# A change to a kernel

A Trainium2 kernel in Tile for eight cores. Each change is traced through the code before it is run; then its result is given, and at the end why.

## The inputs

From the reference program:

~~~python
D_MODEL = 1024
BATCH = 1
SEQ = 512
DEPTH = 1
CHUNK = 64
HEAD_DIM = 64
H_SB = 8
H_CH = 8
W_SB = H_SB * HEAD_DIM
W_CH = H_CH * HEAD_DIM
MIX_WIDTH = W_SB + W_CH
LOOKBACK = 8
BAND = (LOOKBACK + 1) * CHUNK
REL_CLIP = 128
Q_BLOCK = 128
D_FF = 2816
PLE_DIM = 256
EPS = 1e-6
NEG_INF = -1e30
kernel_name = "hybrid_stickbreak_chunkattn_macaron_block"
_drawn_inputs = setup_float32
def setup_float32(seed: int = 0) -> dict:
    key = jax.random.key(0)
    ks = jax.random.split(key, 24)
    f32 = jnp.float32
    def w(k, shape, fan_in):
        return jax.random.normal(k, shape, f32) * (fan_in ** -0.5)
    def gain(k, n):
        return 1.0 + 0.05 * jax.random.normal(k, (DEPTH, n), f32)
    return {
        "x": jax.random.normal(ks[0], (BATCH, SEQ, D_MODEL), f32),
        "p": jax.random.normal(ks[1], (DEPTH, BATCH, SEQ, PLE_DIM), f32),
        "g_ffn1_pre": gain(ks[2], D_MODEL),
        "g_ffn1_post": gain(ks[3], D_MODEL),
        "w_ffn1_gate": w(ks[4], (DEPTH, D_MODEL, D_FF), D_MODEL),
        "w_ffn1_up": w(ks[5], (DEPTH, D_MODEL, D_FF), D_MODEL),
        "w_ffn1_down": w(ks[6], (DEPTH, D_FF, D_MODEL), D_FF),
        "g_mix_pre": gain(ks[7], D_MODEL),
        "g_mix_post": gain(ks[8], D_MODEL),
        "w_in": w(ks[9], (DEPTH, D_MODEL, 3 * MIX_WIDTH), D_MODEL),
        "g_out_sb": gain(ks[10], W_SB),
        "g_out_ch": gain(ks[11], W_CH),
        "rel_bias": 0.02 * jax.random.normal(ks[12], (DEPTH, H_CH, 2 * REL_CLIP + 1), f32),
        "w_out": w(ks[13], (DEPTH, MIX_WIDTH, D_MODEL), MIX_WIDTH),
        "g_ffn2_pre": gain(ks[14], D_MODEL),
        "g_ffn2_post": gain(ks[15], D_MODEL),
        "w_ffn2_gate": w(ks[16], (DEPTH, D_MODEL, D_FF), D_MODEL),
        "w_ffn2_up": w(ks[17], (DEPTH, D_MODEL, D_FF), D_MODEL),
        "w_ffn2_down": w(ks[18], (DEPTH, D_FF, D_MODEL), D_FF),
        "w_ple_proj": w(ks[19], (DEPTH, PLE_DIM, D_MODEL), PLE_DIM),
        "w_ple_gate": w(ks[20], (DEPTH, D_MODEL, D_MODEL), D_MODEL),
        "g_ple_post": gain(ks[21], D_MODEL),
    }
def setup_float32(seed=0):
    import zlib
    import numpy as np
    out = dict(_drawn_inputs(seed))
    spreads = {}
    factors = {'rel_bias': 8.0, 'g_ffn2_pre': 2.837, 'g_ffn2_post': 4.064, 'g_ple_post': 2.999}
    for name, (base, spread) in spreads.items():
        noise = np.random.default_rng([zlib.crc32(name.encode()), seed]).standard_normal(out[name].shape)
        drawn = base * np.exp(spread * noise) if base else spread * noise
        out[name] = __import__('jax').numpy.asarray(drawn.astype(out[name].dtype))
    for name, factor in factors.items():
        out[name] = (out[name] * factor).astype(out[name].dtype)
    return out
def setup_inputs():
    return {k: jnp.asarray(v).astype(jnp.bfloat16) for k, v in setup_float32(0).items()}
~~~

## The kernel

This version passes the check below.

~~~python
import numpy as np
import ml_dtypes
import concourse.bass as bass
from concourse import mybir
BF = mybir.dt.bfloat16
F32 = mybir.dt.float32
A = mybir.ActivationFunctionType
OP = mybir.AluOpType
AX = mybir.AxisListType
ET = mybir.EngineType
ALL8 = ("core_a", "core_b", "hbm")
GROUPS = [list(range(8))]
EPS = 1e-6
NEG = -1e30
def input_shard_spec():
    return {
        "w_ffn1_gate": (None, None, ALL8),
        "w_ffn1_up": (None, None, ALL8),
        "w_ffn1_down": (None, ALL8, None),
        "w_ffn2_gate": (None, None, ALL8),
        "w_ffn2_up": (None, None, ALL8),
        "w_ffn2_down": (None, ALL8, None),
        "rel_bias": (None, ALL8, None),
    }
def _consts():
    p = np.arange(128)
    ident = (p[:, None] == p[None, :]).astype(np.float32)
    sel = np.zeros((128, 2, 32), np.float32)
    for m in range(2):
        for q in range(128):
            sel[q, m, m * 16 + q % 16] = 1.0
    negl = -(p[:, None] >= p[None, :]).astype(np.float32)
    negones = -np.ones((128, 128), np.float32)
    maskneg = np.where(p[:, None] >= p[None, :], NEG, 0.0).astype(np.float32)
    anti = ident[:, ::-1].copy()
    blk2 = (p[:, None] // 64 == np.arange(2)[None, :]).astype(np.float32) / 512.0
    onehot = (p[:, None] == p[None, :] // 32).astype(np.float32)
    late = np.concatenate([sel.reshape(128, 64), negl, negones, maskneg, anti, blk2, onehot], axis=1)
    quad = (p[:, None] % 32 == p[None, :] % 32).astype(np.float32) / 1024.0
    return ident.astype(ml_dtypes.bfloat16), late.astype(ml_dtypes.bfloat16), quad
def kernel(tc, ins, outs):
    nc = tc.nc
    early_np, late_np, quad_np = _consts()
    early_d = nc.inline_tensor(early_np, name="kearly")
    late_d = nc.inline_tensor(late_np, name="klate")
    quad_d = nc.inline_tensor(quad_np, name="kquad")
    brow_d = nc.dram_tensor("bias_row", [1, 640], BF, kind="Internal")
    x = ins["x"][0]
    PE = nc.tensor
    DV = nc.vector
    AC = nc.scalar
    GP = nc.gpsimd
    SP = nc.sync
    def mm(out, lhsT, rhs, start, stop, free=False):
        return PE.matmul(out, lhsT=lhsT, rhs=rhs, start=start, stop=stop, skip_group_check=free)
    with tc.sbuf_pool(name="sb", bufs=1) as sb, tc.sbuf_pool(name="wk", bufs=2) as wk, \
            tc.psum_pool(name="ps", bufs=8) as ps, \
            tc.manual_schedule(engines={ET.PE, ET.Activation, ET.DVE, ET.Pool}):
        def bank(shape=(128, 512), dt=F32):
            return ps.tile(list(shape), dt, name="bank", tag="bank")
        def gate_on(dma, inst):
            tc.add_manual_dep(
                dma.ins, inst.ins.name,
                mybir.DependencyInfo(mybir.DependencyClass.Sync, mybir.DependencyReason.DATA),
                reason="weights after",
            )
        recv = {f: [sb.tile([128, 1024], BF, name=f"recv{f}{m}") for m in range(4)] for f in (1, 2)}
        ua = {f: [[sb.tile([128, 8, 4, 32], BF, name=f"ua{f}{T}{kh}") for kh in range(2)] for T in range(2)] for f in (1, 2)}
        oa = [sb.tile([128, 8, 32], BF, name=f"oa{T}") for T in range(2)]
        og_ = [sb.tile([128, 8, 256], BF, name=f"oall{T}") for T in range(2)]
        shared = [t[:] for f in (1, 2) for t in recv[f]] + [t[:] for f in (1, 2) for l in ua[f] for t in l]
        shared += [t[:] for t in oa] + [t[:] for t in og_]
        dz = sb.tile([128, 512], BF, name="dz")
        DV.memset(dz[:], 0.0)
        tiny = sb.tile([1, 2], F32, name="tiny")
        DV.memset(tiny[:], 0.0)
        mhalf = sb.tile([128, 2], F32, name="mhalf")
        DV.memset(mhalf[:], -0.5)
        brow = sb.tile([1, 640], BF, name="brow")
        DV.memset(brow[:], 0.0)
        def warm(n):
            b = bank()
            for _ in range(n):
                mm(b[:], dz[:, 0:128], dz[:], True, True)
        def table(func):
            AC.activation(tiny[:, 1:2], tiny[:, 0:1], func)
        xt = [sb.tile([128, 1024], BF, name=f"xt{j}") for j in range(4)]
        xperm = x.rearrange("(H s m a) d -> H m s a d", H=2, s=8, m=2, a=16)
        w1g = sb.tile([128, 8, 352], BF, name="w1g", tag="wgate")
        w1u = sb.tile([128, 8, 352], BF, name="w1u", tag="wup")
        gv = ins["w_ffn1_gate"][0].rearrange("(k p) f -> p k f", p=128)
        uv = ins["w_ffn1_up"][0].rearrange("(k p) f -> p k f", p=128)
        early = sb.tile([128, 128], BF, name="early")
        late = sb.tile([128, 706], BF, name="late")
        gst = sb.tile([8, 128], BF, name="gst")
        gst2 = sb.tile([32, 128], BF, name="gst2")
        def grow(q, dst, n, w):
            return q.dma_start(out=dst, in_=ins[n][0].rearrange("(k p) -> k p", p=w))
        SP.dma_start(out=xt[0][:], in_=xperm[0, 0])
        AC.dma_start(out=early[:], in_=early_d[:, :])
        grow(GP, gst[:], "g_ffn1_pre", 128)
        SP.dma_start(out=xt[1][:], in_=xperm[0, 1])
        table(A.Silu)
        AC.dma_start(out=w1g[:, 0:4, :], in_=gv[:, 0:4, :])
        SP.dma_start(out=w1u[:, 0:4, :], in_=uv[:, 0:4, :])
        for j in (2, 3):
            SP.dma_start(out=xt[j][:], in_=xperm[1, j - 2])
        SP.dma_start(out=w1g[:, 4:8, :], in_=gv[:, 4:8, :])
        SP.dma_start(out=w1u[:, 4:8, :], in_=uv[:, 4:8, :])
        ident = early[:, 0:128]
        sel = late[:, 0:64].rearrange("p (m t) -> p m t", m=2)
        negl = late[:, 64:192]
        negones = late[:, 192:320]
        maskneg = late[:, 320:448]
        anti = late[:, 448:576]
        blk2 = late[:, 576:578]
        onehot = late[0:4, 578:706]
        wd = {f: sb.tile([128, 3, 1024], BF, name=f"w{f}d") for f in (1, 2)}
        def load_down(f, after=None):
            w = ins[f"w_ffn{f}_down"][0]
            ds = [SP.dma_start(out=wd[f][:, 0:2, :], in_=w[0:256, :].rearrange("(k p) d -> p k d", p=128)),
                  SP.dma_start(out=wd[f][0:96, 2, :], in_=w[256:352, :])]
            if after is not None:
                for d in ds:
                    gate_on(d, after)
        load_down(1)
        SP.dma_start(out=late[:], in_=late_d[:, :])
        quad = sb.tile([128, 128], F32, name="quad")
        SP.dma_start(out=quad[:], in_=quad_d[:, :])
        gpost = {}
        pid = SP.partition_id()
        xrow = sb.tile([64, 1024], BF, name="xrow")
        for T in range(2):
            SP.dma_start(out=xrow[32 * T:32 * T + 32, :], in_=x[bass.ds(pid * 32 + 256 * T, 32), :])
        GPOST = ("g_ffn1_post", "g_mix_post", "g_ffn2_post", "g_ple_post")
        grow4 = sb.tile([4, 4, 256], BF, name="grow4")
        for i, n in enumerate(GPOST):
            SP.dma_start(out=grow4[:, i, :], in_=ins[n][0].rearrange("(q c) -> q c", q=4))
        xo = [sb.tile([128, 256], BF, name=f"xo{T}") for T in range(2)]
        gp4 = sb.tile([128, 4, 256], BF, name="gp4")
        gpost = {n: gp4[:, i, :] for i, n in enumerate(GPOST)}
        win = sb.tile([128, 8, 6, 64], BF, name="win")
        wiv = ins["w_in"][0].rearrange("(k p) (b c) -> p k b c", p=128, b=6)
        for b, dst in enumerate((0, 2, 4, 1, 3, 5)):
            SP.dma_start(out=win[:, :, dst, :], in_=wiv[:, :, b, bass.ds(pid * 64, 64)])
        rbrow = sb.tile([1, 257], BF, name="rbrow")
        SP.dma_start(out=rbrow[:], in_=ins["rel_bias"][0])
        winf = win[:].rearrange("p k b d -> p k (b d)")
        ptok = sb.tile([64, 256], BF, name="ptok")
        for T in range(2):
            SP.dma_start(out=ptok[32 * T:32 * T + 32, :], in_=ins["p"][0, 0][bass.ds(pid * 32 + 256 * T, 32), :])
        wo = sb.tile([128, 8, 1024], BF, name="wo")
        wov = ins["w_out"][0].rearrange("(h r d) n -> h d r n", h=2, r=8)
        def load_wo(rh, after):
            for h in range(2):
                gate_on(SP.dma_start(out=wo[64 * h:64 * h + 64, 4 * rh:4 * rh + 4, :], in_=wov[h, :, 4 * rh:4 * rh + 4, :]), after)
        gT = sb.tile([128, 40], F32, name="gT")
        xT = sb.tile([128, 8, 512], BF, name="xT")
        warm(9)
        gps = bank((128, 8), BF)
        PE.transpose(gps[:], gst[:], ident[0:8, 0:8])
        def rs_pow(e, name, n=1):
            r = wk.tile([128, n], F32, name=name)
            GP.tensor_tensor(r[:], e, mhalf[:, 0:n], OP.pow)
            return r
        def stat_tile(j):
            sa = wk.tile([128, 1], F32, name=f"xsa{j}")
            sc = wk.tile([128, 1], F32, name=f"xsc{j}")
            ja = wk.tile([128, 512], BF, name="xja")
            jc = wk.tile([128, 512], BF, name="xjc")
            AC.activation(ja[:], xt[j][:, 0:512], A.Square, accum_out=sa[:])
            DV.scalar_tensor_tensor(jc[:], xt[j][:, 512:1024], 1.0, xt[j][:, 512:1024], OP.mult, OP.mult, accum_out=sc[:])
            e = wk.tile([128, 1], F32, name=f"xe{j}")
            DV.tensor_scalar(e[:], sa[:], sc[:], 1024 * EPS, OP.add, OP.add)
            return rs_pow(e[:], f"xr{j}")
        def diag_tile(j, r):
            dg = wk.tile([128, 128], BF, name=f"xdg{j}")
            DV.tensor_scalar(dg[:], ident, r[:], 32.0, OP.mult, OP.mult)
            return dg
        def turn_tile(j, dg):
            dst = xT[:, :, 128 * j:128 * j + 128]
            for hh in range(2):
                tp = bank((128, 4, 128))
                for k in range(4):
                    kk = 4 * hh + k
                    mm(tp[:, k, :], xt[j][:, 128 * kk:128 * kk + 128], dg[:], True, True)
                if hh == 0:
                    DV.tensor_tensor(dst[:, 0:4, :], tp[:], gT[:, 0:4].unsqueeze(2).to_broadcast([128, 4, 128]), OP.mult)
                else:
                    for k in range(4):
                        AC.activation(dst[:, 4 + k, :], tp[:, k, :], A.Copy, scale=gT[:, 4 + k:5 + k])
        rs = [stat_tile(j) for j in range(2)]
        dgs = [diag_tile(j, rs[j]) for j in range(2)]
        DV.tensor_copy(gT[:, 0:8], gps[:])
        for j in range(2):
            turn_tile(j, dgs[j])
        rs += [stat_tile(j) for j in (2, 3)]
        dgs += [diag_tile(j, rs[j]) for j in (2, 3)]
        for i, n in enumerate(("g_mix_pre", "g_ffn2_pre")):
            grow(GP, gst2[8 * i:8 * i + 8, :], n, 128)
        grow(GP, gst2[16:24, 0:64], "g_out_sb", 64)
        grow(GP, gst2[16:24, 64:128], "g_out_ch", 64)
        grow(GP, gst2[24:32, :], "g_ffn2_post", 128)
        MT = ((0, 128), (128, 128), (256, 96))
        hid = {f: sb.tile([128, 3, 512], BF, name=f"hid{f}", tag="hid") for f in (1, 2)}
        part = [sb.tile([128, 1024], BF, name=f"part{m}", tag=f"part{m}") for m in range(4)]
        gate = {}
        with tc.collective(replica_groups=GROUPS, shared_outs=shared, sems=24) as cc:
            sems = iter(cc.sems)
            def send(dst, src, **pat):
                s = next(sems)
                inc = cc.remote_dma_broadcast_einops(dst, src, remote_sem=s, **pat)
                return s, inc
            def land(token, dst):
                cc.wait_inc(token[0], token[1], acquire=[dst])
            def ffn_up(f, T, rhs_of, wg, wu, mid=None):
                bs = [bank() for _ in MT]
                def evac(m):
                    cn = MT[m][1]
                    s = wk.tile([128, 256], BF, name="silu")
                    AC.activation(s[0:cn, :], bs[m][0:cn, 0:256], A.Silu)
                    dst, a, b = hid[f][0:cn, m, 256 * T:256 * T + 256], s[0:cn, :], bs[m][0:cn, 256:512]
                    if f == 2:
                        dst = dst.rearrange("p (mm s a) -> p s mm a", mm=2, s=8)
                        a, b = (z.rearrange("p (s mm a) -> p s mm a", mm=2, s=8) for z in (a, b))
                    DV.tensor_tensor(dst, a, b, OP.mult)
                order = [(k, m) for k in range(4) for m in range(3)] + [(k, m) for m in range(3) for k in range(4, 8)]
                for n, (k, m) in enumerate(order):
                    c0, cn = MT[m]
                    for g, w in enumerate((wg, wu)):
                        i = mm(bs[m][0:cn, 256 * g:256 * g + 256], w[:, k, c0:c0 + cn], rhs_of(k),
                               k == 0 and g == 0, k == 7, free=True)
                        gate.setdefault((f, T, n // 3), i)
                    if k == 7:
                        evac(m)
                    if (n + 1) / 3 in (mid or {}):
                        for fn in mid[(n + 1) / 3]:
                            fn()
            def ffn_down(f, m, split, mid=None):
                bks = [bank(), bank()]
                def part_mm(h, ks):
                    for k in ks:
                        c0, cn = MT[k]
                        i = mm(bks[h][:], hid[f][0:cn, k, 128 * m:128 * m + 128], wd[f][0:cn, k, 512 * h:512 * h + 512],
                               k == 0, k == 2)
                        gate.setdefault((f, "down", m), i)
                fresh = m % 2 == 0
                if fresh:
                    part_mm(0, (0, 1))
                    part_mm(1, (0, 1))
                for h in range(2):
                    b = bks[h]
                    part_mm(h, (2,) if fresh else (0, 1, 2))
                    c = slice(512 * h, 512 * h + 512)
                    if h == 0:
                        DV.tensor_copy(part[m][:, c], b[:])
                    else:
                        AC.activation(part[m][:, c], b[:], A.Copy)
                    for fn in (mid or {}).get(h, ()):
                        fn()
                    if split or h == 1:
                        c = c if split else slice(0, 1024)
                        land(send(recv[f][m][:, c], part[m][:, c], rearrange="R (S a) c -> S (R a) c"), recv[f][m][:, c])
            def sumsq(src, name, scale=1.0, out=None):
                s = out if out is not None else wk.tile([128, 1], F32, name=name)[:]
                junk = wk.tile([128, 256], BF, name="rjunk")
                AC.activation(junk[:], src, A.Square, scale=scale, accum_out=s)
                return s
            def fold(f, T, cb):
                for j in range(2):
                    for q in range(4):
                        mm(cb[32 * q:32 * q + 32, 0:256], sel[:, j, :], recv[f][2 * T + j][:, 256 * q:256 * q + 256],
                           j == 0, j == 1, free=True)
            def chain(T, src, gp, resid, nm, weight, ssx, hold, first=None):
                if first is not None:
                    first()
                n = 1 if ssx is None else 4
                st = wk.tile([128, 4], F32, name="st4")
                if ssx is not None:
                    DV.tensor_scalar(st[:, 3:4], ssx, 256 * EPS, None, OP.add)
                sumsq(src, "", 1.0 / weight, out=st[:, 0:1])
                t = wk.tile([128, 256], F32, name="pn_t")
                DV.tensor_tensor(t[:], src, gp, OP.mult)
                if ssx is not None:
                    sumsq(t[:], "", out=st[:, 1:2])
                    junk2 = wk.tile([128, 256], BF, name="rjunk3")
                    DV.scalar_tensor_tensor(junk2[:], t[:], 2.0, resid, OP.mult, OP.mult, accum_out=st[:, 2:3])
                yield
                kb = bank((128, 8))
                mm(kb[:, 0:n], quad[:], st[:, 0:n], True, True, free=True)
                e = wk.tile([128, 1], F32, name="ne")
                DV.tensor_scalar(e[:], kb[:, 0:1], EPS / weight ** 2, None, OP.add)
                r = rs_pow(e[:], "nr")
                h = sb.tile([128, 256], BF, name=f"{nm}{T}")
                hold["h"] = h
                if ssx is None:
                    DV.scalar_tensor_tensor(h[:], t[:], r[:], resid, OP.mult, OP.add)
                    return
                s3 = wk.tile([128, 3], F32, name="s3")
                DV.tensor_copy(s3[:], kb[:, 1:4])
                r2 = wk.tile([128, 1], F32, name="r2")
                DV.reciprocal(r2[:], e[:])
                d3 = wk.tile([128, 1], F32, name="d3")
                DV.tensor_scalar(d3[:], s3[:, 0:1], r2[:], s3[:, 2:3], OP.mult, OP.add)
                yield
                q = wk.tile([128, 1], F32, name="q2")
                DV.tensor_scalar(q[:], s3[:, 1:2], r[:], d3[:], OP.mult, OP.add)
                rr = rs_pow(q[:], "nr2")
                DV.scalar_tensor_tensor(h[:], t[:], r[:], resid, OP.mult, OP.add)
                hold["r"] = rr
                yield
            def turn_h(h, d, cb):
                for j in range(2):
                    mm(cb[:, 256 + 128 * j:384 + 128 * j], h[:, 128 * j:128 * j + 128], d, True, True, free=True)
                return cb[:, 256:512].rearrange("p (j q t) -> p q j t", j=2, q=4)
            def diag(hold):
                hold["d"] = wk.tile([128, 128], BF, name="diag")
                DV.tensor_scalar(hold["d"][:], ident, hold["r"][:], None, OP.mult)
            def gather(f, T, hold, g0):
                pT = turn_h(hold["h"], hold["d"][:], hold["cb"])
                u = sb.tile([128, 4, 2, 32], BF, name=f"u{f}{T}")
                g = gT[:, g0:g0 + 8].rearrange("p (q j) -> p q j", q=4).unsqueeze(3)
                for kh in range(2):
                    qs = slice(2 * kh, 2 * kh + 2)
                    DV.tensor_tensor(u[:, qs], pT[:, qs], g[:, qs].to_broadcast([128, 2, 2, 32]), OP.mult)
                    land(send(ua[f][T][kh][:].rearrange("p r k t -> p r (k t)"),
                              u[:, qs].rearrange("p q j t -> p (q j t)"), repeat="R p f -> S p R f"), ua[f][T][kh][:])
            def hsq(h, name):
                s = sb.tile([128, 1], F32, name=name)
                return sumsq(h[:], "", out=s[:])
            qT = sb.tile([128, 512], BF, name="qT")
            kT = sb.tile([128, 512], BF, name="kT")
            v = sb.tile([128, 4, 128], BF, name="v")
            def qkv(T):
                qb, kb, vb = bank((128, 256)), bank((128, 256)), bank((128, 256))
                c = slice(256 * T, 256 * T + 256)
                def qk(kh):
                    for k in range(4 * kh, 4 * kh + 4):
                        rhs = ua[1][T][kh][:, :, k % 4, :]
                        i = mm(qb[:], winf[:, k, 0:128], rhs, k == 0, k == 7)
                        gate.setdefault(("qkv", T, kh), i)
                        mm(kb[:], winf[:, k, 128:256], rhs, k == 0, k == 7)
                def vv(kh):
                    for k in range(4 * kh, 4 * kh + 4):
                        for r in range(8):
                            p0 = 32 * (r % 4)
                            c0 = 128 * (r // 4)
                            mm(vb[p0:p0 + 32, c0:c0 + 128], ua[1][T][kh][:, r, k % 4, :], winf[:, k, 256:384],
                               k == 0 and r < 4, k == 7, free=True)
                qk(0)
                vv(0)
                yield
                qk(1)
                yield
                AC.activation(qT[:, c], qb[:], A.Copy, scale=0.125)
                DV.tensor_copy(kT[:, c], kb[:])
                yield
                vv(1)
                yield
                DV.tensor_copy(v[:, 2 * T:2 * T + 2, :].rearrange("p a b -> p (a b)"), vb[:])
            btile = sb.tile([128, 512], BF, name="btile")
            class Attention:
                def __init__(self, T):
                    self.T, self.nkt = T, 2 * T + 2
                    self.lo, self.hi = 256 * T, 256 * T + 256
                    self.q0 = {kt: max(self.lo, 128 * kt) for kt in range(self.nkt)}
                    self.qts = (2 * T + 1, 2 * T)
                    self.nmax, self.es, self.P, self.dg, self.pb, self.ptT = {}, {}, {}, {}, {}, {}
                def zreg(self, kt, a=None):
                    a = self.q0[kt] if a is None else a
                    o = 256 * (kt % 2)
                    return self.zb[kt // 2][:, o + a - self.q0[kt]:o + self.hi - self.q0[kt]]
                def sreg(self, t, kt):
                    o = 256 * kt
                    return t[:, o:o + self.hi - self.q0[kt]]
                def width(self, b):
                    return 384 if b == self.T else 512
                def z(self):
                    self.z_sb()
                    self.z_ch()
                def z_sb(self):
                    T, nkt = self.T, self.nkt
                    self.zb = [bank() for _ in range(T + 1)]
                    for kt in reversed(range(nkt)):
                        mm(self.zreg(kt), kT[0:64, 128 * kt:128 * kt + 128], qT[0:64, self.q0[kt]:self.hi],
                           kt % 2 == 1, False, free=True)
                        if kt >= 2 * T:
                            mm(self.zreg(kt)[:, 0:128], ident, maskneg, False, True, free=True)
                def z_ch(self):
                    T, qts = self.T, self.qts
                    if T == 0:
                        c = bank()
                        self.creg = {1: c[:, 0:256], 0: c[:, 256:384]}
                    else:
                        self.creg = {qt: bank()[:, 0:128 * qt + 128] for qt in qts}
                    for qt in qts:
                        mm(self.creg[qt], qT[64:128, 128 * qt:128 * qt + 128], kT[64:128, 0:128 * qt + 128],
                           T == 1 or qt == 1, False, free=True)
                def bias(self):
                    for qt in self.qts:
                        mm(self.creg[qt], anti, btile[:, 128 * (3 - qt):512], False, True, free=True)
                def softplus(self):
                    T = self.T
                    self.sp = sb.tile([128, 512 * (T + 1)], BF, name=f"sp{T}")
                    for b in reversed(range(T + 1)):
                        w = self.width(b)
                        AC.activation(self.sp[:, 512 * b:512 * b + w], self.zb[b][:, 0:w], A.Softplus)
                def rowmax(self, qt):
                    self.nmax[qt] = wk.tile([128, 1], F32, name=f"nmax{qt}")
                    DV.tensor_reduce(self.nmax[qt][:], self.creg[qt], AX.X, OP.max, negate=True)
                def cumsum(self):
                    for kt in reversed(range(self.nkt)):
                        mm(self.zreg(kt), negl, self.sreg(self.sp, kt), False, True, free=True)
                        for kp in range(kt + 1, self.nkt):
                            mm(self.zreg(kt, self.q0[kp]), negones, self.sreg(self.sp, kp), False, True, free=True)
                def exps(self):
                    self.exp_ch()
                    self.exp_sb()
                def exp_ch(self):
                    for qt in self.qts:
                        self.P[qt] = sb.tile([128, 128 * qt + 128], BF, name=f"P{qt}")
                        self.es[qt] = wk.tile([128, 1], F32, name=f"esum{qt}")
                        AC.activation(self.P[qt][:], self.creg[qt], A.Exp, bias=self.nmax[qt][:], accum_out=self.es[qt][:])
                def exp_sb(self):
                    T = self.T
                    self.at = sb.tile([128, 512 * (T + 1)], BF, name=f"at{T}")
                    for b in range(T + 1):
                        w = self.width(b)
                        AC.activation(self.at[:, 512 * b:512 * b + w], self.zb[b][:, 0:w], A.Exp)
                def recip(self, qt):
                    ri = wk.tile([128, 1], F32, name=f"erec{qt}")
                    DV.reciprocal(ri[:], self.es[qt][:])
                    self.dg[qt] = wk.tile([128, 128], BF, name=f"edg{qt}")
                    DV.tensor_scalar(self.dg[qt][:], ident, ri[:], None, OP.mult)
                def pt(self, qt):
                    self.pb[qt] = bank()
                    for kt in range(qt + 1):
                        c = slice(128 * kt, 128 * kt + 128)
                        mm(self.pb[qt][:, c], self.P[qt][:, c], self.dg[qt][:], True, True, free=True)
                def pt_evac(self, qt):
                    w = 128 * qt + 128
                    self.ptT[qt] = sb.tile([128, w], BF, name=f"ptT{qt}")
                    DV.tensor_copy(self.ptT[qt][:], self.pb[qt][:, 0:w])
                def pv(self):
                    T, nkt = self.T, self.nkt
                    ob = bank((128, 256))
                    for kt in range(nkt):
                        mm(ob[0:64, self.q0[kt] - self.lo:256], v[:, kt, 0:64], self.sreg(self.at, kt), kt == 0, kt == nkt - 1,
                           free=True)
                    n = 0
                    for qt in self.qts:
                        for kt in range(qt + 1):
                            c = 128 * qt - self.lo
                            mm(ob[64:128, c:c + 128], v[:, kt, 64:128], self.ptT[qt][:, 128 * kt:128 * kt + 128],
                               n == 0, kt == qt, free=True)
                            n += 1
                    osb = sb.tile([128, 256], BF, name=f"osb{T}")
                    DV.tensor_copy(osb[:], ob[:])
                    land(send(oa[T][:], osb[:].rearrange("p (s t) -> p s t", s=8), rearrange="R p S t -> S p R t"), oa[T][:])
            def w_out(T, hold):
                sq = sb.tile([128, 8, 32], BF, name=f"osq{T}")
                AC.activation(sq[:], oa[T][:], A.Square)
                og = sb.tile([128, 8, 32], BF, name=f"og{T}")
                DV.tensor_tensor(og[:], oa[T][:], gT[:, 24:32].unsqueeze(2).to_broadcast([128, 8, 32]), OP.mult)
                ssr = sb.tile([128, 32], BF, name=f"ssr{T}")
                with nc.allow_low_precision("eight squares, averaged over 512"):
                    DV.tensor_reduce(ssr[:], sq[:].rearrange("p r t -> p t r"), AX.X, OP.add)
                cb = bank()
                Fs = (cb, bank())
                stb = bank((128, 8))
                for r in range(8):
                    for q in range(4):
                        for e in range(2):
                            i = mm(Fs[e][32 * q:32 * q + 32, 0:256], og[64 * e:64 * e + 64, r, :],
                               wo[64 * e:64 * e + 64, r, 256 * q:256 * q + 256], r == 0, r == 7, free=True)
                    gate.setdefault(f"wo{T}", i)
                    if r == 1:
                        for q in range(4):
                            mm(stb[32 * q:32 * q + 32, 0:2], ssr[:], blk2, True, True, free=True)
                        e2 = wk.tile([128, 2], F32, name="one")
                        DV.tensor_scalar(e2[:], stb[:, 0:2], EPS, None, OP.add)
                        ors = rs_pow(e2[:], "onr", n=2)
                fb = wk.tile([128, 256], F32, name="fb")
                AC.activation(fb[:], Fs[1][:, 0:256], A.Copy, scale=ors[:, 1:2])
                f2 = wk.tile([128, 256], F32, name="f2")
                DV.scalar_tensor_tensor(f2[:], cb[:, 0:256], ors[:, 0:1], fb[:], OP.mult, OP.add)
                hold["f"], hold["cb"] = f2, cb
            H1 = [{}, {}]
            H2 = [{}, {}]
            H3 = [{}, {}]
            S = {}
            def adv(g):
                return lambda: next(g, None)
            xss = [None, None]
            def chain1(T):
                cb = bank()
                H1[T]["cb"] = cb
                return chain(T, cb[:, 0:256], gpost["g_ffn1_post"], xo[T][:], "h1", 0.5, xss[T], H1[T],
                             first=lambda: fold(1, T, cb))
            def late_chain(make):
                box = []
                def step():
                    if not box:
                        box.append(make())
                    next(box[0], None)
                return step
            def setup():
                gps2 = bank((128, 32), BF)
                PE.transpose(gps2[:], gst2[:], ident[0:32, 0:32])
                DV.tensor_copy(gT[:, 8:40], gps2[:])
                DV.tensor_scalar(brow[:, 0:384], brow[:, 0:384], rbrow[:, 256:257], None, OP.add)
                rv = rbrow[:, 1:256]
                DV.tensor_copy(brow[:, 384:639], bass.AP(rv.tensor, rv.offset + 254, [rv.ap[0], [-1, 255]]))
                xb = bank()
                for T in range(2):
                    for q in range(4):
                        mm(xb[32 * q:32 * q + 32, 256 * T:256 * T + 256], ident[0:64, 32 * T:32 * T + 32],
                           xrow[:, 256 * q:256 * q + 256], True, True, free=True)
                for T in range(2):
                    AC.activation(xo[T][:], xb[:, 256 * T:256 * T + 256], A.Copy)
                for i in range(2):
                    gb = bank()
                    mm(gb[:], onehot, grow4[:, 2 * i:2 * i + 2, :].rearrange("p a b -> p (a b)"), True, True)
                    DV.tensor_copy(gp4[:, 2 * i:2 * i + 2, :].rearrange("p a b -> p (a b)"), gb[:])
                for T in range(2):
                    xss[T] = hsq(xo[T], f"xoss{T}")
            ffn_up(1, 0, lambda k: xT[:, k, 0:256], w1g, w1u,
                   {5: [lambda: turn_tile(2, dgs[2])], 6: [lambda: turn_tile(3, dgs[3])]})
            for m in (0, 1):
                ffn_down(1, m, False)
            c1A = late_chain(lambda: chain1(0))
            ffn_up(1, 1, lambda k: xT[:, k, 256:512], w1g, w1u,
                   {1: [setup], 7 / 3: [c1A], 11 / 3: [c1A], 13 / 3: [c1A], 16 / 3: [lambda: diag(H1[0])],
                    18 / 3: [lambda: gather(1, 0, H1[0], 8)]})
            SP.dma_start(out=brow_d[:, :], in_=brow[:])
            SP.dma_start(out=btile[:], in_=bass.AP(brow_d, 0, [[1, 128], [1, 512]]))
            load_wo(0, gate[(1, 1, 0)])
            ffn_down(1, 2, False)
            ffn_down(1, 3, True)
            table(A.Softplus)
            DV.memset(btile[64:128, 448:512], NEG)
            qkvA = qkv(0)
            next(qkvA)
            next(qkvA)
            next(qkvA)
            c1B = late_chain(lambda: chain1(1))
            c1B()
            next(qkvA)
            load_wo(1, gate[("qkv", 0, 0)])
            attA = Attention(0)
            attA.z_sb()
            c1B()
            attA.softplus()
            attA.z_ch()
            attA.bias()
            attA.rowmax(1)
            c1B()
            attA.rowmax(0)
            attA.cumsum()
            diag(H1[1])
            attA.exps()
            warm(3)
            gather(1, 1, H1[1], 8)
            attA.recip(1)
            attA.recip(0)
            next(qkvA, None)
            warm(2)
            attA.pt(1)
            attA.pt_evac(1)
            attA.pt(0)
            attA.pt_evac(0)
            warm(1)
            attA.pv()
            h1ss = [hsq(H1[T]["h"], f"h1ss{T}") for T in range(2)]
            table(A.Softplus)
            qkvB = qkv(1)
            next(qkvB)
            w_out(0, H2[0])
            next(qkvB)
            w2g = sb.tile([128, 8, 352], BF, name="w2g", tag="wgate")
            w2u = sb.tile([128, 8, 352], BF, name="w2u", tag="wup")
            gate_on(SP.dma_start(out=w2g[:], in_=ins["w_ffn2_gate"][0].rearrange("(k p) f -> p k f", p=128)), gate[("qkv", 1, 0)])
            gate_on(SP.dma_start(out=w2u[:], in_=ins["w_ffn2_up"][0].rearrange("(k p) f -> p k f", p=128)), gate[("qkv", 1, 0)])
            def chain2(T):
                return chain(T, H2[T]["f"][:], gpost["g_mix_post"], H1[T]["h"][:], "h2", 1.0, h1ss[T], H2[T])
            c2A = chain2(0)
            attB = Attention(1)
            next(c2A)
            next(qkvB)
            next(qkvB)
            next(c2A)
            attB.z_sb()
            next(c2A)
            attB.softplus()
            attB.z_ch()
            attB.bias()
            diag(H2[0])
            gather(2, 0, H2[0], 16)
            attB.rowmax(3)
            attB.cumsum()
            attB.rowmax(2)
            attB.exps()
            attB.recip(3)
            warm(2)
            attB.pt(3)
            attB.recip(2)
            attB.pt_evac(3)
            next(qkvB, None)
            table(A.Silu)
            def pt_B():
                attB.pt(2)
                attB.pt_evac(2)
            def wout_B():
                w_out(1, H2[1])
                S["c2B"] = chain2(1)
                next(S["c2B"])
            def step2B():
                next(S["c2B"])
            ffn_up(2, 0, lambda k: ua[2][0][k // 4][:, :, k % 4, :], w2g, w2u,
                   {2 / 3: [pt_B], 5 / 3: [attB.pv], 11 / 3: [wout_B], 15 / 3: [step2B], 17 / 3: [step2B],
                    20 / 3: [lambda: diag(H2[1])], 22 / 3: [lambda: gather(2, 1, H2[1], 16)]})
            load_down(2, gate[(2, 0, 2)])
            ffn_down(2, 0, False)
            ffn_down(2, 1, False)
            wp = sb.tile([128, 2, 1024], BF, name="wp")
            wg = sb.tile([128, 8, 1024], BF, name="wg")
            gate_on(SP.dma_start(out=wp[:], in_=ins["w_ple_proj"][0].rearrange("(k p) n -> p k n", p=128)), gate["wo1"])
            for h in range(4):
                gate_on(SP.dma_start(
                    out=wg[:, 2 * h:2 * h + 2, :],
                    in_=ins["w_ple_gate"][0, 256 * h:256 * h + 256, :].rearrange("(k p) n -> p k n", p=128)), gate["wo1"])
            ppT = bank((128, 2, 64), BF)
            for k in range(2):
                PE.transpose(ppT[:, k, :], ptok[:, 128 * k:128 * k + 128], ident[0:64, 0:64])
            pTs = sb.tile([128, 2, 64], BF, name="pTs")
            DV.tensor_copy(pTs[:], ppT[:])
            proj = sb.tile([128, 512], F32, name="proj")
            def ple_proj():
                pb = bank()
                for T in range(2):
                    for k in range(2):
                        for q in range(4):
                            mm(pb[32 * q:32 * q + 32, 256 * T:256 * T + 256], pTs[:, k, 32 * T:32 * T + 32],
                               wp[:, k, 256 * q:256 * q + 256], T == 0 and k == 0, k == 1, free=True)
                AC.activation(proj[:], pb[:], A.Copy)
            def chain3(T):
                cb = bank()
                H3[T]["cb"] = cb
                return chain(T, cb[:, 0:256], gpost["g_ffn2_post"], H2[T]["h"][:], "h3", 0.5, None, H3[T],
                             first=lambda: fold(2, T, cb))
            def gate_mm(gt, lhs, ks):
                for k in ks:
                    for q in range(4):
                        mm(gt[32 * q:32 * q + 32, :], lhs[:, k, :], wg[:, k, 256 * q:256 * q + 256], k == 0, k == 7, free=True)
            def ple_norm_in(T, gate_in):
                th = wk.tile([128, 256], F32, name="th")
                AC.activation(th[:], gate_in, A.Tanh, scale=0.5)
                e = wk.tile([128, 256], F32, name="e")
                DV.scalar_tensor_tensor(e[:], th[:], 1.0, proj[:, 256 * T:256 * T + 256], OP.add, OP.mult)
                ss = sumsq(e[:], "ess")
                t = wk.tile([128, 256], F32, name="et")
                DV.tensor_tensor(t[:], e[:], gpost["g_ple_post"], OP.mult)
                return ss, t
            def ple_norm_out(T, ss, t, h3):
                rbk = bank((128, 8))
                mm(rbk[:, 0:1], quad[:], ss, True, True, free=True)
                ee = wk.tile([128, 1], F32, name="ne")
                DV.tensor_scalar(ee[:], rbk[:, 0:1], 4 * EPS, None, OP.add)
                r = rs_pow(ee[:], "nr")
                o = sb.tile([128, 256], BF, name=f"o{T}")
                DV.scalar_tensor_tensor(o[:], t[:], r[:], h3[:], OP.mult, OP.add)
                ov = outs[0][0, 256 * T:256 * T + 256, :].rearrange("(r t) (q c) -> q t r c", r=8, q=4)
                for qq in range(2):
                    p = slice(64 * qq, 64 * qq + 64)
                    land(send(og_[T][p], o[p, :], repeat="R p f -> S p R f"), og_[T][p])
                for q in range(4):
                    eng = AC if T == 1 and q % 2 else SP
                    eng.dma_start(out=ov[q], in_=og_[T][32 * q:32 * q + 32])
            def ple_first():
                cb = H3[0]["cb"]
                h3 = H3[0]["h"]
                pT = turn_h(h3, ident, cb)
                h3T = sb.tile([128, 8, 32], BF, name="h3T0")
                DV.tensor_copy(h3T[:].rearrange("p (q j) t -> p q j t", q=4), pT)
                yield
                gt = bank((128, 256))
                gate_mm(gt, h3T, range(8))
                ss, t = ple_norm_in(0, gt[:])
                yield
                ple_norm_out(0, ss, t, h3)
            def ple_resid():
                hb = bank()
                pT = turn_h(H2[1]["h"], ident, hb)
                h2T = sb.tile([128, 8, 32], BF, name="h2T")
                DV.tensor_copy(h2T[:].rearrange("p (q j) t -> p q j t", q=4), pT)
                yield
                gt = bank((128, 256))
                gate_mm(gt, h2T, range(8))
                AC.activation(hg[:], gt[:], A.Copy)
            def fold_T(fb, j, kh):
                for k in range(4 * kh, 4 * kh + 4):
                    mm(fb[:, k, :], recv[2][2 + j][:, 128 * k:128 * k + 128], sel[:, j, :], j == 0 and k == 0, j == 1, free=True)
            def ple_last(hg):
                cb = bank((128, 256))
                fb = bank((128, 8, 32))
                tT = sb.tile([128, 8, 32], BF, name="tT")
                gc = gT[:, 32:40].unsqueeze(2)
                def fold_j(j, qs):
                    for q in qs:
                        mm(cb[32 * q:32 * q + 32, :], sel[:, j, :], recv[2][2 + j][:, 256 * q:256 * q + 256],
                           j == 0, j == 1, free=True)
                fold_T(fb, 0, 0)
                fold_T(fb, 0, 1)
                fold_j(0, range(4))
                fold_T(fb, 1, 0)
                fold_j(1, (0, 1))
                fold_T(fb, 1, 1)
                fold_j(1, (2, 3))
                ss = sumsq(cb[:], "rss", 2.0)
                gt = bank((128, 256))
                for kh in range(2):
                    ks = slice(4 * kh, 4 * kh + 4)
                    DV.tensor_tensor(tT[:, ks, :], fb[:, ks, :], gc[:, ks].to_broadcast([128, 4, 32]), OP.mult)
                gate_mm(gt, tT, range(4))
                kb = bank((128, 8))
                mm(kb[:, 0:1], quad[:], ss, True, True, free=True)
                gate_mm(gt, tT, range(4, 8))
                e = wk.tile([128, 1], F32, name="ne")
                DV.tensor_scalar(e[:], kb[:, 0:1], 4 * EPS, None, OP.add)
                r = rs_pow(e[:], "nr")
                t = wk.tile([128, 256], F32, name="pn_t")
                DV.tensor_tensor(t[:], cb[:], gpost["g_ffn2_post"], OP.mult)
                lg = sb.tile([128, 256], F32, name="lg")
                DV.scalar_tensor_tensor(lg[:], gt[:], r[:], hg[:], OP.mult, OP.add)
                h3 = sb.tile([128, 256], BF, name="h31")
                DV.scalar_tensor_tensor(h3[:], t[:], r[:], H2[1]["h"][:], OP.mult, OP.add)
                ss2, t2 = ple_norm_in(1, lg[:])
                ple_norm_out(1, ss2, t2, h3)
            hg = sb.tile([128, 256], F32, name="hg")
            pR = late_chain(ple_resid)
            c3A = late_chain(lambda: chain3(0))
            pA = late_chain(ple_first)
            ffn_up(2, 1, lambda k: ua[2][1][k // 4][:, :, k % 4, :], w2g, w2u,
                   {2: [ple_proj], 3: [pR], 4: [c3A], 5: [c3A], 7: [pA], 8: [pA]})
            ffn_down(2, 2, False)
            ffn_down(2, 3, True)
            pR()
            pA()
            ple_last(hg)
~~~

## The check

Each version is built for the chip and then run in the instruction-level simulator with its race detector on. The run must end, and the outputs must be finite and agree with the reference within bounds. A version can fail by a data race, a semaphore race, a deadlock, NaN or inf, wrong values, a read of memory that it has not written, or a refusal by the build. The simulator fills memory that was never written with NaN and refuses most reads of bytes that still belong to an earlier tile. Tile gives a tile its slot at its first write; tiles of one tag take their slots in the order in which the code first writes them, while other ready work may be reordered; a deadlock over slots is found when the kernel is built.

## Change 1, to the kernel above

~~~diff
--- before.py
+++ after.py
@@ -348,12 +348,13 @@
                             mm(vb[p0:p0 + 32, c0:c0 + 128], ua[1][T][kh][:, r, k % 4, :], winf[:, k, 256:384],
                                k == 0 and r < 4, k == 7, free=True)
                 qk(0)
-                vv(0)
                 yield
                 qk(1)
                 yield
                 AC.activation(qT[:, c], qb[:], A.Copy, scale=0.125)
                 DV.tensor_copy(kT[:, c], kb[:])
+                yield
+                vv(0)
                 yield
                 vv(1)
                 yield
@@ -530,8 +531,8 @@
                 ffn_down(1, m, False)
             c1A = late_chain(lambda: chain1(0))
             ffn_up(1, 1, lambda k: xT[:, k, 256:512], w1g, w1u,
-                   {1: [setup], 7 / 3: [c1A], 11 / 3: [c1A], 13 / 3: [c1A], 16 / 3: [lambda: diag(H1[0])],
-                    18 / 3: [lambda: gather(1, 0, H1[0], 8)]})
+                   {1: [setup], 7 / 3: [c1A], 13 / 3: [c1A], 15 / 3: [c1A], 18 / 3: [lambda: diag(H1[0])],
+                    20 / 3: [lambda: gather(1, 0, H1[0], 8)]})
             SP.dma_start(out=brow_d[:, :], in_=brow[:])
             SP.dma_start(out=btile[:], in_=bass.AP(brow_d, 0, [[1, 128], [1, 512]]))
             load_wo(0, gate[(1, 1, 0)])
@@ -544,18 +545,19 @@
             next(qkvA)
             next(qkvA)
             c1B = late_chain(lambda: chain1(1))
+            next(qkvA)
             c1B()
             next(qkvA)
             load_wo(1, gate[("qkv", 0, 0)])
             attA = Attention(0)
             attA.z_sb()
+            attA.z_ch()
             c1B()
             attA.softplus()
-            attA.z_ch()
             attA.bias()
             attA.rowmax(1)
+            attA.rowmax(0)
             c1B()
-            attA.rowmax(0)
             attA.cumsum()
             diag(H1[1])
             attA.exps()
@@ -601,7 +603,7 @@
             attB.rowmax(2)
             attB.exps()
             attB.recip(3)
-            warm(2)
+            next(qkvB)
             attB.pt(3)
             attB.recip(2)
             attB.pt_evac(3)
@@ -625,10 +627,11 @@
             wp = sb.tile([128, 2, 1024], BF, name="wp")
             wg = sb.tile([128, 8, 1024], BF, name="wg")
             gate_on(SP.dma_start(out=wp[:], in_=ins["w_ple_proj"][0].rearrange("(k p) n -> p k n", p=128)), gate["wo1"])
-            for h in range(4):
+            def load_wg(h, after):
                 gate_on(SP.dma_start(
                     out=wg[:, 2 * h:2 * h + 2, :],
-                    in_=ins["w_ple_gate"][0, 256 * h:256 * h + 256, :].rearrange("(k p) n -> p k n", p=128)), gate["wo1"])
+                    in_=ins["w_ple_gate"][0, 256 * h:256 * h + 256, :].rearrange("(k p) n -> p k n", p=128)), after)
+            load_wg(0, gate["wo1"])
             ppT = bank((128, 2, 64), BF)
             for k in range(2):
                 PE.transpose(ppT[:, k, :], ptok[:, 128 * k:128 * k + 128], ident[0:64, 0:64])
@@ -742,6 +745,8 @@
             pA = late_chain(ple_first)
             ffn_up(2, 1, lambda k: ua[2][1][k // 4][:, :, k % 4, :], w2g, w2u,
                    {2: [ple_proj], 3: [pR], 4: [c3A], 5: [c3A], 7: [pA], 8: [pA]})
+            for h in (1, 2, 3):
+                load_wg(h, gate[(2, 1, 0)])
             ffn_down(2, 2, False)
             ffn_down(2, 3, True)
             pR()
~~~

### Trace

1. The hunks in order.
   - `qkv`: `vv(0)` moves from the first stage to a new fourth stage, after the `qT`/`kT` evacuation. It touches PSUM tile `vb` (tag `bank`, 8 slots), and the generator now has five yields.
   - `ffn_up(1, 1, ...)`: the `mid` keys for `c1A`, `diag` and `gather` move to 7/3, 13/3, 15/3, 18/3 and 20/3.
   - A-phase driver: one more `next(qkvA)`, `attA.z_ch()` before the second `c1B()`, `attA.rowmax(0)` before the third.
   - B-phase driver: `warm(2)` becomes `next(qkvB)`.
   - `wg` load: the four-part loop becomes `load_wg(h, after)`, and only `h = 0` is issued at the old place.
   - After `ffn_up(2, 1, ...)`: `load_wg` for h = 1, 2, 3, gated on `gate[(2, 1, 0)]`.

2. Does every stage of `qkv` still run before `v` is used? The new stages are qk(0); qk(1); evacuation; vv(0); vv(1); copy to `v`. For A there are three `next(qkvA)` before `c1B` is made, one added after it, one after the first `c1B()`, and `next(qkvA, None)` after the recips. That is six resumptions for six stages. `kT`/`qT` are written on the third, before `attA.z_sb()`, and `v` on the sixth, before `attA.pv()`. For B there is one before `w_out(0, ...)`, one after it, two between the `c2A` steps, the new one in place of `warm(2)`, and `next(qkvB, None)`, again six. The third precedes `attB.z_sb()`, and the sixth precedes `attB.pv` inside `ffn_up(2, 0, ...)`. The counts match.

3. Does `vb` still accumulate correctly? The start flag is `k == 0 and r < 4`. At k=0, r=0..3 each start one quadrant at columns 0:128 and clear that quadrant's bits over the bank. r=4..7 then write columns 128:256 with the bits clear, so they overwrite. k=1..7 add. The Trainium skill's PSUM page states that clearing is per bank and quadrant, and that matmuls start and complete in program order. `vv(0)` still precedes `vv(1)` on the same queue and no other tile shares the bank, so the sum is unchanged.

4. Do the slots of tag `bank` hold out? `vb` now takes its slot at the later `vv(0)`. In A, before the second `c1B()`, the live tiles are `vb`, the chain's `cb`, one `zb` and the bank `c`; `kb` of the chain makes five. In B, `vb` is first written after the w_out tiles. At `z_ch` the live set is `vb`, `cb`, two `zb` and two `creg` banks, six, with older statistics banks already consumed by earlier DVE and ACT reads. By `attB.pt(3)`, `gather(2, 0, ...)` has read `cb` and `exps` has read `zb` and `creg`, so `pb` has room. The new `vv(1)` sits in the same held `vb`. No wait for a release lies behind the PE instruction that needs the slot.

5. Are the new `ffn_up(1, 1, ...)` keys met, and in dependency order? The test is `(n + 1) / 3 in mid`. `setup` runs at n=2, the first `c1A` at n=6, the second at n=12, the third at n=14, `diag` at n=17, `gather` at n=19. All are below 24, and each float is formed by the same division. `setup` fills `xo`, `xss` and `gp4` before the first step makes the chain. The third step sets `hold["r"]` before `diag` reads it, and `diag` sets `hold["d"]` before `gather`. The evacuation of m=0 falls at n=15, between steps, and does not use the chain's tiles.

6. Do the moved `z_ch` and `rowmax(0)` read anything early? `z_ch` reads `qT` and `kT`, complete by the third stage, and writes a bank of its own. For T=0, `creg[1]` starts the bank and `creg[0]` follows without start at columns 256:384 and overwrites. `bias` is still before both `rowmax` calls, and `rowmax(0)` precedes `exp_ch`, which reads `nmax`. These moves change order only between independent data.

7. Who writes `wg` before it is read? `wg` is `[128, 8, 1024]`. `load_wg(0, ...)` writes `wg[:, 0:2, :]`; h=1, 2, 3 write k = 2:4, 4:6 and 6:8. The readers are in `gate_mm`: `rhs = wg[:, k, 256 * q:256 * q + 256]`. The callers are `ple_first`, the second stage of `ple_resid`, and `ple_last`.

8. Where does each caller run? In `ffn_up(2, 1, ...)` the entries are `{2: [ple_proj], 3: [pR], 4: [c3A], 5: [c3A], 7: [pA], 8: [pA]}`. `pR` at n=8 runs only the first stage of `ple_resid`: `turn_h` and the copy to `h2T`, then a yield, with no `wg`. Its second stage comes after `ffn_down(2, 3, True)`, behind the new loads.

9. `pA` at 7 (n=20) runs `ple_first` up to its first yield, writing `h3T`. `pA` at 8 (n=23) resumes it: `gt = bank((128, 256))`, then `gate_mm(gt, h3T, range(8))`. That reads `wg` for k=0..7, still inside `ffn_up`. k=0 and k=1 are covered by `load_wg(0, gate["wo1"])`. k=2 is the first trip outside it: `wg[:, 2, 0:256]` has no earlier writer in the code. The same holds for k=3 to 7, that is 6 × 1024 × 2 = 12288 bytes per partition out of 16384.

10. Could the later loads still run first? `for h in (1, 2, 3): load_wg(h, gate[(2, 1, 0)])` is written after the whole `ffn_up` call, so after the reads. Tile follows dependencies in code order: the read at n=23 finds no writer to wait for, and the later DMA is a write after a read, which must wait for that matmul. The gate on the first matmul of `ffn_up(2, 1, ...)` is only a lower bound on the DMA's start; it cannot make the earlier reader wait. Being released early does not turn the order round.

11. Could those bytes hold valid data by another route? `wg` comes from `sb` (bufs=1) under its own name, with no explicit tag; `w1g` and `w2g` use tag `wgate`. No other line writes these columns. The tile has its slot through the h=0 write, so the matmul at k=2 reads a part of an allocated tile that nothing has filled, where the simulator has NaN.

12. Is there a cycle as well? `gate[(2, 1, 0)]` is the first matmul of that call, recorded by `setdefault`, and exists when the loads are traced. The DMAs wait on it and on the earlier reads, and neither waits on the DMAs. `pR()` and `ple_last` read `wg` after the loads and are ordered behind them. No deadlock follows.

13. Weighing: the regrouped `qkv`, the chain keys and the slot counts hold. The fault is the read of `wg[:, 2:8, :]` by `ple_first` before any load of it, certain on every schedule because the code order fixes it. The loads are ordered after the reads, so it is not a race. NaN in `gt` and the T=0 output would be the consequence, but the unwritten read itself comes first. The forecast is a failure by a read of never-written memory.

Verdict before the run: it reads memory that it has not written, or goes out of bounds (chance of passing: 3 in 100).

### Result

The version read memory that it had not written, or went out of bounds.

~~~text
concourse.bass_interp.WorkerFailure: Worker process crashed during simulation: 2 (exit code 1), 3 (exit code 1), 4 (exit code 1), 5 (exit code 1), 6 (exit code 1), 7 (exit code 1), 8 (exit code 1)
Worker 2 raised RuntimeError: Attempt to read data for sbuf tensor wg_1289 (id: 216) accessed memory that's uninitialized
(The other workers' errors are in this exception's `raised`, and on stderr.)
~~~

## Trying a fix

Steps 9 and 10 found this fault: the uninitialized `wg_1289` of the message is `wg[:, 2:8, :]`, read at n=23. Steps 9 and 10 found this fault: a repair that keeps the gate on `gate[(2, 1, 0)]` must write the loads of h = 1, 2, 3 before that read but after `gate[(2, 1, 0)]` exists; key 1 (n=2) keeps the gate.

~~~diff
--- before.py
+++ after.py
@@ -744,8 +744,9 @@
             c3A = late_chain(lambda: chain3(0))
             pA = late_chain(ple_first)
+            def load_wg_rest():
+                for h in (1, 2, 3):
+                    load_wg(h, gate[(2, 1, 0)])
             ffn_up(2, 1, lambda k: ua[2][1][k // 4][:, :, k % 4, :], w2g, w2u,
-                   {2: [ple_proj], 3: [pR], 4: [c3A], 5: [c3A], 7: [pA], 8: [pA]})
-            for h in (1, 2, 3):
-                load_wg(h, gate[(2, 1, 0)])
+                   {1: [load_wg_rest], 2: [ple_proj], 3: [pR], 4: [c3A], 5: [c3A], 7: [pA], 8: [pA]})
             ffn_down(2, 2, False)
             ffn_down(2, 3, True)
~~~

The loads now precede every `gate_mm`, so the read of k=2 to 7 waits for them. The new risk is a cycle, since the matmuls at n=23 wait for DMAs that wait for the matmul at n=0. That matmul is earlier on the same queue and needs no `wg`, so none closes. No tile or space is added. A fault hidden in the regrouped `qkv` could still show, but its counts hold. Chance of passing: 90 in 100.

The patched version passed the check.

The run confirms that the patched version passes in the simulator; it was not run on a chip. The patch cures the fault and adds no order beyond the read's real need for its data. It keeps the split load and the gate on `gate[(2, 1, 0)]`, giving up only the place behind the call. Key 2 would also stand before the read. No run tested the regrouped `qkv` hunk alone.

## Why change 1 failed

The deciding rule is that Tile derives dependencies from the order in which the code accesses a tile; it comes from the stated framework behaviour, and the order itself is in the code. Before change 1 the loop over `range(4)` wrote all of `wg` ahead of `ffn_up(2, 1, ...)`, which protected the reads inside that call.

On a chip (not run) the fault would remain: the matmuls would use whatever bytes SBUF held there as weights for the T=0 output, so that output could not be relied on.

The trace in hindsight. The forecast was right, by the real cause. Steps 9 and 10 decided it. Step 1 has one false detail: the keys "move to 7/3, 13/3, 15/3, 18/3 and 20/3", whereas 7/3 was already the first `c1A` key, so four entries moved. The patched version keeps the regrouped `qkv`, the new `ffn_up(1, 1, ...)` keys and the `z_ch` and `rowmax` moves, which supports steps 2 to 6 in the simulator. It also contains the gate on `gate[(2, 1, 0)]`, so step 12's finding of no cycle agrees with that run, although the loads stand at another place there.

To carry over. When a weight load is split and part of it moved past a call that takes callbacks, list the callbacks that run inside the call and check that every slice they read is loaded earlier in code order. A gate on an early instruction does not move the load ahead of those reads.
